# A change to a kernel

A Trainium2 kernel in raw Bass. Each change is traced through the code before it is run; then its result is given, and at the end why.

## The inputs

From the reference program:

~~~python
D_MODEL = 1024
BATCH = 1
SEQ = 256
DEPTH = 2
DEC_BATCH = 8
DEC_SEQ = 4
PAST_LEN = 2048
PAGE_SIZE = 128
N_META = 16
POOL_WINDOWS = (2, 4, 8, 16)
N_POOL_GROUPS = len(POOL_WINDOWS)
POOL_GROUP = D_MODEL // N_POOL_GROUPS
POOL_CTX = max(POOL_WINDOWS) - 1
CONV_WIDTH = 31
CONV_CTX = CONV_WIDTH - 1
D_FF = ((8 * D_MODEL // 3 + 255) // 256) * 256
N_EXPERTS = 8
TOP_K = 2
N_POOL_LAYERS = (DEPTH + 1) // 2
N_CONV_LAYERS = DEPTH // 2
DEEPNORM_ALPHA = float((2 * DEPTH) ** 0.25)
DEEPNORM_BETA = float((8 * DEPTH) ** -0.25)
LN_EPS = 1e-5
kernel_name = "hybrid_pool_conformer_deepnorm_moe_step"
_drawn_inputs = setup_inputs
def setup_inputs(seed: int = 0) -> dict:
    key = jax.random.key(seed)
    ks = jax.random.split(key, 32)
    n = lambda k, shape, s: jax.random.normal(k, shape, jnp.float32) * s
    D, F, E = D_MODEL, D_FF, N_EXPERTS
    NP, NC = N_POOL_LAYERS, N_CONV_LAYERS
    return {
        "x_prompt": n(ks[0], (BATCH, SEQ, D), 1.0),
        "x_sample": n(ks[1], (DEC_BATCH, DEC_SEQ, D), 1.0),
        "state_pool": n(ks[2], (NP, DEC_BATCH, POOL_CTX, D), 1.0),
        "state_conv": n(ks[3], (NC, DEC_BATCH, CONV_CTX, D), 0.5),
        "meta": n(ks[4], (N_META, D), 1.0),
        "pool_w": n(ks[5], (NP, N_POOL_GROUPS, POOL_GROUP, POOL_GROUP), DEEPNORM_BETA * POOL_GROUP ** -0.5),
        "pool_scale": 1.0 + n(ks[6], (NP, D), 0.1),
        "conv_w1": n(ks[7], (NC, D, 2 * D), D ** -0.5),
        "conv_b1": n(ks[8], (NC, 2 * D), 0.02),
        "conv_dw": n(ks[9], (NC, CONV_WIDTH, D), CONV_WIDTH ** -0.5),
        "conv_dw_b": n(ks[10], (NC, D), 0.02),
        "conv_ln_g": 1.0 + n(ks[11], (NC, D), 0.05),
        "conv_ln_b": n(ks[12], (NC, D), 0.02),
        "conv_w2": n(ks[13], (NC, D, D), DEEPNORM_BETA * D ** -0.5),
        "conv_b2": n(ks[14], (NC, D), 0.02),
        "ln_mix_g": 1.0 + n(ks[15], (DEPTH, D), 0.05),
        "ln_mix_b": n(ks[16], (DEPTH, D), 0.02),
        "ln_ffn_g": 1.0 + n(ks[17], (DEPTH, D), 0.05),
        "ln_ffn_b": n(ks[18], (DEPTH, D), 0.02),
        "ffn_w_gate": n(ks[19], (NP, D, F), D ** -0.5),
        "ffn_w_up": n(ks[20], (NP, D, F), D ** -0.5),
        "ffn_w_down": n(ks[21], (NP, F, D), DEEPNORM_BETA * F ** -0.5),
        "moe_router": n(ks[22], (NC, D, E), D ** -0.5),
        "moe_w_gate": n(ks[23], (NC, E, D, F), D ** -0.5),
        "moe_w_up": n(ks[24], (NC, E, D, F), D ** -0.5),
        "moe_w_down": n(ks[25], (NC, E, F, D), DEEPNORM_BETA * F ** -0.5),
    }
def setup_inputs(seed=0):
    import zlib
    import numpy as np
    out = dict(_drawn_inputs(seed))
    spreads = {}
    factors = {'conv_b1': 2.691,
     'conv_dw_b': 3.008,
     'conv_ln_g': 2.682,
     'conv_ln_b': 10.099,
     'conv_b2': 4.054}
    for name, (base, spread) in spreads.items():
        noise = np.random.default_rng([zlib.crc32(name.encode()), seed]).standard_normal(out[name].shape)
        drawn = base * np.exp(spread * noise) if base else spread * noise
        out[name] = __import__('jax').numpy.asarray(drawn.astype(out[name].dtype))
    for name, factor in factors.items():
        out[name] = (out[name] * factor).astype(out[name].dtype)
    return out
~~~

## The kernel

This version passes the check below. Parts that the changes do not touch are left out, as marked.

~~~python
from contextlib import ExitStack
import concourse.bass as bass
from concourse import mybir
F32 = mybir.dt.float32
F32R = mybir.dt.float32r
I32 = mybir.dt.int32
U32 = mybir.dt.uint32
ALU = mybir.AluOpType
ACT = mybir.ActivationFunctionType
AX = mybir.AxisListType
P = 128
RAW = 11
# ... lines 13 to 16 left out
def build_trunk(nc, x_prompt, x_sample, state_pool, state_conv, meta, pool_w, pool_scale, conv_w1,
# ... lines 18 to 21 left out
    D = x_prompt.shape[2]
    KC = D // P
    SEQ = x_prompt.shape[1]
    SB, ST_ = x_sample.shape[:2]
    META = meta.shape[0]
    PCTX = state_pool.shape[2]
    CCTX = state_conv.shape[2]
    TAPS = conv_dw.shape[1]
    F = ffn_w_gate.shape[2]
    E = moe_router.shape[2]
    NPR = META + SEQ
    NS = SB * ST_
    NT = NPR + NS
    NM = SEQ + NS
    ALPHA = float(4) ** 0.25
    HALF = D // 2
    TW = 256
    TR = 2
    NJ = F // TW
    FC = F // P
    IN_ROWS = (P, P, NT - 2 * P)
    OUT_ROWS = (P, P, NM - 2 * P)
# ... lines 44 to 47 left out
    NW2 = D // TW
    T_MOE = T_W2 + NW2
    TE = 3 * NJ
    assert TE % RAW == 0 and TE % SPLIT == 0
    with ExitStack() as ctx:
# ... lines 53 to 69 left out
        ident = const("ident", [P, P])
        mean_mat = const("mean_mat", [P, P])
        ones = const("ones", [P, P])
        before = const("before", [P, P])
        slot_no = const("slot_no", [P, P])
        vec = const("vec", [P, 104 + KC * TAPS])
        eps = const("eps", [P, 1])
        router = const("router", [P, KC, E])
        logits = const("logits", [P, 3, E])
# ... lines 79 to 81 left out
        prob = const("prob", [P, 3, 4])
        pick1 = const("pick1", [P, 3, E])
        pick2 = const("pick2", [P, 3, E])
        taken = const("taken", [P, 3, E])
        gate = const("gate", [P, 3, 1 + E])
        slot_of = const("slot_of", [P, 3, E + 1])
        most = const("most", [P, 1])
        most_i = const("most_i", [P, 1], I32)
# ... lines 90 to 101 left out
        zT = area("zT", [P, KC, NT], F32, 0)
# ... lines 103 to 117 left out
        vrows = at("vrows", [P, 3, P], F32, slot(10))
# ... lines 119 to 124 left out
        UP = CCTX + NPR
        UEXT = UP + SB * (CCTX + ST_)
# ... lines 127 to 142 left out
        acc = area("acc", [P, 3, D], F32, M0 + 24576)
# ... lines 144 to 151 left out
        sel_t = area("sel_t", [P, NM], F32R, M1 + 12288)
        g_row = area("g_row", [P, D], F32, M1 + 13440)
        b_row = area("b_row", [P, D], F32, M1 + 17536)
        yy_hi = area("yy_hi", [P, D], F32R, 0)
        yy_lo = area("yy_lo", [P, D], F32R, 4096)
        sel = area("sel", [P, 3, P], F32R, 8192)
        ps = [ctx.enter_context(nc.psum_tensor(f"bank{i}", [P, 512], F32)) for i in range(8)]
        def sem(name):
            return ctx.enter_context(nc.semaphore(name))
# ... lines 161 to 164 left out
        vec_landed = sem("vec_landed")
        router_landed = sem("router_landed")
# ... lines 167 to 172 left out
        tile_used = sem("tile_used")
        consts_ready = sem("consts_ready")
        ctx_zeroed = sem("ctx_zeroed")
        turned = sem("turned")
        evac_v = sem("evac_v")
        evac_a = sem("evac_a")
# ... lines 179 to 182 left out
        resid_ready = sem("resid_ready")
        scaled = sem("scaled")
        pooled = sem("pooled")
        z_done = sem("z_done")
        mean_done = sem("mean_done")
# ... lines 188 to 192 left out
        y_done = sem("y_done")
        gains_ready = sem("gains_ready")
        xhi_done = sem("xhi_done")
        xlo_done = sem("xlo_done")
# ... lines 197 to 200 left out
        down_done = sem("down_done")
# ... lines 202 to 211 left out
        prod_done = sem("prod_done")
        prod_used = sem("prod_used")
        routed = sem("routed")
        gap_ready = sem("gap_ready")
        exp_done = sem("exp_done")
# ... lines 217 to 222 stand in the diff
        gathered = sem("gathered")
        xg_hi_done = sem("xg_hi_done")
        xg_lo_done = sem("xg_lo_done")
        h_turned = sem("h_turned")
        ht_hi_done = sem("ht_hi_done")
# ... lines 228 to 231 left out
        yy_lo_done = sem("yy_lo_done")
# ... lines 233 to 240 left out
        V_SCALE, V_B1, V_DWB, V_CG, V_CB, V_B2, V_MG, V_MB, V_FG, V_FB, V_DW = (
            0, 8, 24, 32, 40, 48, 56, 72, 88, 96, 104)
        def v(col):
            return vec[:, col:col + 1]
# ... lines 245 to 249 left out
        uext_s = uext[:, :, UP:UEXT].rearrange("p c (j b) -> p c b j", b=SB)
        dw_cols = vec[:, V_DW:V_DW + KC * TAPS].rearrange("p (k c) -> p k c", c=KC)
        norms = [
            (lambda c: zT[:, c, :], NT, V_MG, V_MB),
            (lambda c: zT[:, c, :], NT, V_FG, V_FB),
# ... lines 255 to 263 stand in the diff
        T_CONVJ = N_IN
        T_UJ = T_CONVJ + len(CONV_JOBS)
        T_XJ = T_UJ + len(U_JOBS)
        A_IN = 5
        A_CONV = A_IN + len(CONV_JOBS)
        A_U = A_CONV + len(U_JOBS)
# ... lines 270 to 275 stand in the diff
        ACT_DIAGS = (5, 7)
        def diag_slot(j):
            return (T_W2 + j) % SPLIT
        block = ctx.enter_context(nc.Block())
        @block.sync
        def _(sp):
            def load(t, src, dst):
                if t >= RAW:
                    sp.wait_ge(split_ready, t - RAW + 1)
# ... lines 285 to 290 stand in the diff
            sp.dma_start(poolw[:], pool_w[0].rearrange("g (c p) e -> p g c e", p=P)).then_inc(poolw_landed, 16)
# ... lines 292 to 297 stand in the diff
                for k in range(2):
                    lo = k * D + i * TW
                    load(T_W1 + 2 * i + k, conv_w1[0, :, lo:lo + TW].rearrange("(c p) f -> p c f", p=P), wide)
            sp.wait_ge(jlo_done, NJ)
            for i in range(2):
                sp.dma_start(sconv[0:4 * CCTX, i, :],
# ... lines 304 to 306 left out
            def expert_tile(e, j):
# ... lines 308 to 314 left out
                if kind == 2:
                    src = moe_w_down[0].rearrange("e (j r) f -> (e j) r f", r=TW)[bass.ds(e * NJ + i, 1)]
# ... lines 317 to 319 left out
            def load_expert(n, e, j):
                t = T_MOE + j
                sp.wait_ge(split_ready, n * TE + (t - RAW + 1))
                src, dst = expert_tile(e, j) if j < TE else expert_tile((e + 1) % E, j - TE)
# ... lines 324 to 363 left out
        def _(pool):
# ... lines 365 to 384 left out
            for step in plan:
                j = int(step[1])
                if step[0] == "d":
                    q, k0, k1 = DIAGS[j]
                    if j < SPLIT:
                        pool.wait_ge(tile_used, T_W2 + j - SPLIT + 1)
# ... lines 391 to 393 left out
                    pool.tensor_tensor(out, ident[:].unsqueeze(1).to_broadcast([P, k1 - k0, P]),
                                       dw_lo[:, k0:k1, q - Q0:q - Q0 + 1].to_broadcast([P, k1 - k0, P]),
                                       ALU.mult).then_inc(diag_lo_done, 1)
                else:
                    if j == 0:
                        pool.wait_ge(u_done, KC)
                        pool.wait_ge(tile_used, T_W2)
# ... lines 401 to 406 left out
                    pool.tensor_tensor(prod[:, j % 2].rearrange("p (b t) k -> p b t k", b=SB), windows, taps,
                                       ALU.mult).then_inc(prod_done, 1)
            pool.wait_ge(var_done, 4)
            pool.memset(xn_hi[:, 2, :].bitcast(F32), 0.0).then_inc(ctx_zeroed, 1)
            pool.memset(xn_lo[:, 2, :].bitcast(F32), 0.0).then_inc(ctx_zeroed, 1)
        N_CONSTS = 10
        @block.scalar
        def _(act):
# ... lines 415 to 432 stand in the diff
                    if t >= SPLIT:
                        act.wait_ge(tile_used, t - SPLIT + 1)
                else:
                    act.wait_ge(raw_landed[t % RAW], n * (16 * TE // RAW) + 16 * (t // RAW + 1))
                    act.wait_ge(tile_used, n * TE + (t - SPLIT + 1))
                act.copy(w_hi[t % SPLIT][:], raw[t % RAW][:]).then_inc(hi_ready, 1)
            n_evac = 0
            for job, (i, half) in enumerate(IN_JOBS):
                c0 = half * 4
                src = ps[job % 8][:, :].rearrange("p (c n) -> p c n", c=4)
                if i == "pool":
                    act.wait_ge(turned, job + 1)
# ... lines 445 to 447 left out
                    last.then_inc(evac_a, 1)
                elif half == 1 and i in (0, 1):
                    act.wait_ge(turned, job + 1)
                    act.copy(pext[:, c0:c0 + 4, PCTX + P * i:PCTX + P * (i + 1)], src).then_inc(evac_a, 1)
                elif half == 1 and i == 2:
                    act.wait_ge(turned, job + 1)
# ... lines 454 to 469 left out
            def norm(L, following):
                z, n, g, b = norms[L]
                preload(ACT.Sqrt)
                for c in range(KC):
                    act.wait_ge(xc_done, KC * L + c + 1)
                    act.activation(sq[:, c, 0:n], z(c), ACT.Square).then_inc(sq_done, 1)
                act.wait_ge(var_done, L + 1)
                act.activation(rs[:, 0:n], ps[1][:, 0:n], ACT.Sqrt, bias=eps[:, 0:1]).then_inc(std_done, 1)
                preload(following)
# ... lines 479 to 515 left out
            for k, (i, half) in enumerate(CONV_JOBS):
                act.wait_ge(turned, T_CONVJ + k + 1)
                src = ps[2 + k][:, :].rearrange("p (c n) -> p c n", c=4)
# ... lines 519 to 565 left out
            for k, (part, half) in enumerate(U_JOBS):
                act.wait_ge(turned, T_UJ + k + 1)
                n = (CCTX, NS)[part]
                act.copy(unat[0:n, part, half * HALF:(half + 1) * HALF],
                         ps[U_BANKS[k]][0:n, :]).then_inc(evac_a, 1)
# ... lines 571 to 581 left out
            for c in range(KC):
                act.wait_ge(yg_done, KC * 3 + c + 1)
                act.activation(norms[3][0](c), norms[3][0](c), ACT.Identity,
                               bias=v(norms[3][3] + c)).then_inc(y_done, 1)
            for k, (i, half) in enumerate(X_JOBS):
                n = OUT_ROWS[i]
                act.wait_ge(turned, T_XJ + k + 1)
                if i == 2:
# ... lines 590 to 599 stand in the diff
                    act.wait_ge(gathered, 2 * g + (k + 1))
                    act.copy(xg_hi[:, 4 * k:4 * k + 4, :],
                             ps[1 + 2 * k][:, :].rearrange("p (c n) -> p c n", c=4)).then_inc(xg_hi_done, 1)
            def one_pass(r):
                xg_evac(r * RTOT)
                with act.Fori(0, E) as e:
                    n = r * E + e
                    t0 = n * TE
                    def silu(j, gate_tile):
                        act.wait_ge(tile_used, t0 + (T_MOE + gate_tile + 1))
                        act.wait_ge(h_done, n * NJ + (FC + j))
                        act.activation(sgn[:], ps[j % 2][:, 0:TW], ACT.Silu).then_inc(silu_done, 1)
                    def turn_evac(j):
                        act.wait_ge(h_turned, n * NJ + (j + 1))
# ... lines 614 to 631 left out
                    act.wait_ge(tile_used, t0 + (T_MOE + TE))
                    for k in range(2):
                        act.copy(yy_hi[:, k * HALF:(k + 1) * HALF], ps[6 + k][:, :]).then_inc(yy_hi_done, 1)
            one_pass(0)
            act.wait_ge(flag_ready, 1)
# ... lines 637 to 644 left out
            for i in range(3):
                n = OUT_ROWS[i]
                act.wait_ge(fin_recip, i + 1)
                act.activation(acc[0:n, i, :], acc[0:n, i, :], ACT.Identity, scale=std3[0:n, i:i + 1],
                               bias=shift3[0:n, i:i + 1]).then_inc(fin_norm, 1)
        @block.tensor
        def _(pe):
            pe.wait_ge(consts_ready, N_CONSTS)
# ... lines 653 to 671 stand in the diff
                    for c in range(4):
                        last = pe.transpose(dst[:, c, 0:n], xin[0:n, i, (c0 + c) * P:(c0 + c + 1) * P], ident[0:n, 0:n])
                last.then_inc(turned, 1)
# ... lines 675 to 691 stand in the diff
                        pe.wait_ge(z_done, Z_BEFORE[L] + 1)
# ... lines 693 to 699 stand in the diff
                last.then_inc(var_done, 1)
            def feature_block(banks, n, t, blocks, x_base=None):
                wh, wl = wide(w_hi[t % SPLIT]), wide(w_lo[t % SPLIT])
                for c in range(KC):
                    if x_base is not None:
                        pe.wait_ge(xlo_done, x_base + c + 1)
                    for bank, s in zip(banks, blocks):
                        cols = slice(s * P, (s + 1) * P)
# ... lines 708 to 712 left out
            for i in range(NJ):
                for kind in range(2):
# ... lines 715 to 723 left out
                    last.then_inc(tile_used, 1)
            pe.wait_ge(h_done, FC)
            for i in range(NJ):
# ... lines 727 to 729 left out
                wh, wl = tall(w_hi[t % SPLIT]), tall(w_lo[t % SPLIT])
                for s in range(TR):
                    for c in range(KC):
                        cols = slice(c * P, (c + 1) * P)
                        for k, (w, x) in enumerate(((wh, h_hi), (wh, h_lo), (wl, h_hi))):
# ... lines 735 to 743 stand in the diff
            for k, (i, half) in enumerate(CONV_JOBS):
                n = 4 * CCTX
                for c in range(4):
                    f = 4 * half + c
                    last = pe.transpose(ps[2 + k][:, c * P:c * P + n], sconv[0:n, i, f * P:(f + 1) * P], ident[0:n, 0:n])
                last.then_inc(turned, 1)
            pe.wait_ge(evac_a, A_CONV)
            for i in range(NW1 // 2):
                for kind in range(2):
# ... lines 753 to 761 left out
                    last.then_inc(tile_used, 1)
            pe.wait_ge(u_done, KC)
            for k, (part, half) in enumerate(U_JOBS):
                dst = ps[U_BANKS[k]]
                for c in range(4):
                    f = 4 * half + c
                    src = uext[:, f, UP - CCTX:UP] if part == 0 else uext[:, f, UP + CCTX * SB:UEXT]
                    n = (CCTX, NS)[part]
                    last = pe.transpose(dst[0:n, c * P:(c + 1) * P], src, ident[:])
                last.then_inc(turned, 1)
            for j, (q, k0, k1) in enumerate(DIAGS):
# ... lines 773 to 776 left out
                for k in range(k0, k1):
                    cols = slice((k - k0) * P, (k - k0 + 1) * P)
                    for m, (w, x) in enumerate(((w_hi, uc_hi), (w_hi, uc_lo), (w_lo, uc_hi))):
                        last = pe.matmul(ps[2 + c][:, 0:SEQ], w[diag_slot(j)][:, cols], x[:, c, k:k + SEQ],
                                         start=(k == 0 and m == 0), stop=(k == TAPS - 1 and m == 2))
                last.then_inc(diag_used, 1)
            pe.wait_ge(evac_a, A_U)
            norm(2)
# ... lines 785 to 803 stand in the diff
                    last = pe.transpose(ps[(3 + k) % 8][0:n, c * P:(c + 1) * P],
                                        zT[:, f, META + P * i:META + P * i + n], ident[:])
                last.then_inc(turned, 1)
            pe.wait_ge(mask_ready, 1)
# ... lines 808 to 819 stand in the diff
                    for c in range(4):
                        f = (4 * k + c) * P
                        for m in range(6):
                            x, i = (xn_hi, xn_lo)[m % 2], m // 2
                            last = pe.matmul(ps[1 + 2 * k][:, c * P:(c + 1) * P], x[:, i, f:f + P], sel[:, i, :],
                                             start=(m == 0), stop=(m == 5))
                    last.then_inc(gathered, 1)
            def scatter(y_count):
                pe.wait_ge(yy_lo_done, y_count)
                for k in range(6):
                    i, half = k // 2, k % 2
# ... lines 831 to 835 left out
            def one_pass(r):
                gather(r * RTOT)
                with pe.Fori(0, E) as e:
# ... lines 839 to 855 left out
                    def down(j, t):
# ... lines 857 to 859 left out
                        for s in range(TR):
                            for half in range(2):
                                cols = slice(half * HALF, (half + 1) * HALF)
# ... lines 863 to 911 left out
        def _(dve):
            steps = [0]
            def link(ins):
                steps[0] += 1
                ins.then_inc(dve_step, 1)
                dve.wait_ge(dve_step, steps[0])
            def lo(t, n=None):
                dve.wait_ge(hi_ready, t + 1 if n is None else n * TE + (t + 1))
                dve.tensor_tensor(w_lo[t % SPLIT][:], raw[t % RAW][:], w_hi[t % SPLIT][:],
                                  ALU.subtract).then_inc(split_ready, 1)
            for job, (i, half) in enumerate(IN_JOBS):
                src = ps[job % 8][:, :].rearrange("p (c n) -> p c n", c=4)
                if half == 0 and i in (0, 1):
                    dve.wait_ge(turned, job + 1)
                    dve.tensor_copy(pext[:, 0:4, PCTX + P * i:PCTX + P * (i + 1)], src).then_inc(evac_v, 1)
                elif half == 0 and i == 2:
                    dve.wait_ge(turned, job + 1)
                    dve.tensor_copy(pext[:, 0:4, PCTX + 2 * P:PCTX + NPR], src[:, :, 0:META])
                    for c in range(4):
                        last = dve.tensor_copy(pext_s[:, c, :, PCTX:PCTX + ST_],
                                               src[:, c, META:META + NS].rearrange("p (b j) -> p b j", b=SB))
                    last.then_inc(evac_v, 1)
# ... lines 934 to 945 stand in the diff
                cur, other, have = win_a, win_b, 2
                link(dve.tensor_tensor(cur[:, :, 1:PEXT], x[:, :, 1:PEXT], x[:, :, 0:PEXT - 1], ALU.add))
                while have < w:
                    lo_col = 2 * have - 1
                    link(dve.tensor_tensor(other[:, :, lo_col:PEXT], cur[:, :, lo_col:PEXT],
                                           cur[:, :, lo_col - have:PEXT - have], ALU.add))
# ... lines 952 to 955 left out
                for c in range(2):
                    link(dve.tensor_tensor(out[:, c, 0:w], cur[:, c, PCTX:PCTX + w], recip[:, 0:w], ALU.mult))
                    link(dve.tensor_tensor(out[:, c, 0:w], out[:, c, 0:w], x[:, c, PCTX:PCTX + w], ALU.subtract))
                    cur_s = cur[:, c, PCTX + NPR:PEXT].rearrange("p (b j) -> p b j", b=SB)[:, :, PCTX:PCTX + ST_]
                    last = dve.scalar_tensor_tensor(
# ... lines 961 to 973 stand in the diff
                    lo(T_W2)
                dve.wait_ge(mean_done, L + 1)
                dve.wait_ge(z_done, Z_BEFORE[L] + (KC if L != 2 else 1))
                if L == 2:
# ... lines 978 to 983 stand in the diff
                def low(c):
                    dve.wait_ge(xhi_done, KC * L + c + 1)
                    if L < 2:
                        dve.wait_ge(yg_done, KC * L + c + 1)
                        ins = dve.scalar_tensor_tensor(out=x_lo[:, c, 0:n], in0=z(c), scalar=v(b + c),
                                                       in1=x_hi[:, c, 0:n], op0=ALU.add, op1=ALU.subtract)
                    else:
                        ins = dve.tensor_tensor(x_lo[:, c, 0:n], z(c), x_hi[:, c, 0:n], ALU.subtract)
                    ins.then_inc(xlo_done, 1)
                for c in range(KC):
                    dve.scalar_tensor_tensor(out=z(c), in0=z(c), scalar=v(g + c), in1=rs[:, 0:n],
                                             op0=ALU.mult, op1=ALU.mult).then_inc(yg_done, 1)
                    if L < 3 and c >= 1:
                        low(c - 1)
                if L < 3:
                    low(KC - 1)
            dve.wait_ge(z_done, KC)
            dve.tensor_scalar(vec[:, V_SCALE:V_SCALE + KC], vec[:, V_MB:V_MB + KC], ALPHA, None, ALU.mult)
            dve.scalar_tensor_tensor(out=vec[:, V_B2:V_B2 + KC], in0=vec[:, V_FB:V_FB + KC], scalar=ALPHA,
                                     in1=vec[:, V_B2:V_B2 + KC], op0=ALU.mult, op1=ALU.add).then_inc(gains_ready, 1)
# ... lines 1004 to 1038 left out
            def convolve(pair, count):
                for _ in range(count):
                    for q in (2 * pair, 2 * pair + 1):
                        k = taps_done[q]
                        out, src = cacc[:, q, 0:SEQ], uext[:, q, META + k:META + k + SEQ]
                        if k == 0:
                            ins = dve.tensor_scalar(out, src, v(V_DW + q), v(V_DWB + q), ALU.mult, ALU.add)
                        else:
                            dve.wait_ge(conv_step, len(convolved) - convolved[::-1].index(q))
                            ins = dve.scalar_tensor_tensor(out=out, in0=src, scalar=v(V_DW + KC * k + q), in1=out,
# ... lines 1049 to 1052 left out
            for i in range(NW1 // 2):
# ... lines 1054 to 1060 left out
                for s in range(2):
                    q = 2 * i + s
                    dve.wait_ge(sig_done, q + 1)
                    src = ps[2 * (q % 4)]
# ... lines 1065 to 1071 left out
            for c in range(NPE):
                dve.wait_ge(uc_hi_done, c + 1)
                dve.tensor_tensor(uc_lo[:, c, :], uext[:, Q0 + c, META:META + UW], uc_hi[:, c, :],
                                  ALU.subtract).then_inc(uc_lo_done, 1)
            def sum_windows(c):
                dve.wait_ge(prod_done, c + 1)
                dve.tensor_reduce(cacc[:, c, SEQ:NM], prod[:, c % 2], AX.X, ALU.add).then_inc(prod_used, 1)
# ... lines 1079 to 1083 left out
            dve.tensor_tensor(cacc[:, :, SEQ:NM], cacc[:, :, SEQ:NM],
                              vec[:, V_DWB:V_DWB + KC].unsqueeze(2).to_broadcast([P, KC, NS]), ALU.add).then_inc(z_done, 1)
# ... lines 1086 to 1088 left out
            for i in range(NW2):
                lo(T_W2 + 2 + i)
                dve.wait_ge(tile_used, T_W2 + i + 1)
                for s in range(2):
                    q = 2 * i + s
                    dve.wait_ge(scaled, KC + q + 1)
                    dve.tensor_tensor(zT[:, q, META:NT], zT[:, q, META:NT], ps[q][:, 0:NM], ALU.add).then_inc(z_done, 1)
            norm(3)
# ... lines 1097 to 1103 stand in the diff
            link(last)
            for i in range(3):
                last = dve.max_index(top_i[:, i, :], top_v[:, i, :], logits[:, i, :])
            link(last)
            dve.tensor_tensor(prob[:, :, 0:1], top_v[:, :, 1:2], top_v[:, :, 0:1], ALU.subtract).then_inc(gap_ready, 1)
            link(dve.tensor_copy(top_f[:], top_i[:, :, 0:2]))
            for i in range(3):
                for k, pick in enumerate((pick1, pick2)):
                    last = dve.tensor_scalar(pick[:, i, :], slot_no[:, 0:E], top_f[:, i, k:k + 1], None, ALU.is_equal)
            link(last)
            for i in range(3):
# ... lines 1115 to 1151 stand in the diff
                if i == 2:
                    dve.wait_ge(ctx_zeroed, 4)
# ... lines 1154 to 1159 stand in the diff
                    n = OUT_ROWS[i]
                    cols = slice(half * HALF, (half + 1) * HALF)
                    dve.wait_ge(spread, done + (k + 1))
                    dve.scalar_tensor_tensor(out=acc[0:n, i, cols], in0=ps[SCATTER_BANKS[k]][0:n, :],
                                             scalar=gate[0:n, i, bass.ds(col, 1)], in1=acc[0:n, i, cols],
                                             op0=ALU.mult, op1=ALU.add).then_inc(summed, 1)
            def xg_low(g):
                for k in range(2):
                    dve.wait_ge(xg_hi_done, 2 * g + (k + 1))
                    dve.tensor_tensor(xg_lo[:, 4 * k:4 * k + 4, :],
                                      ps[1 + 2 * k][:, :].rearrange("p (c n) -> p c n", c=4),
                                      xg_hi[:, 4 * k:4 * k + 4, :], ALU.subtract).then_inc(xg_lo_done, 1)
            def one_pass(r):
                xg_low(r * RTOT)
                with dve.Fori(0, E) as e:
                    n = r * E + e
                    def mult(j, up_tile):
                        dve.wait_ge(silu_done, n * NJ + (FC + j + 1))
                        dve.wait_ge(tile_used, n * TE + (T_MOE + up_tile + 1))
                        dve.tensor_tensor(hn[:], sgn[:], ps[2 + j % 2][:, 0:TW], ALU.mult).then_inc(h_done, 1)
                    def turn_low(j):
                        dve.wait_ge(ht_hi_done, n * NJ + (j + 1))
                        dve.tensor_tensor(ht_lo[:], ps[4 + j % 2][:, 0:TR * P].rearrange("p (c n) -> p c n", c=TR),
                                          ht_hi[:], ALU.subtract).then_inc(ht_lo_done, 1)
# ... lines 1184 to 1186 left out
                    dve.wait_ge(h_done, n * NJ + (FC + 1))
                    add_scattered(e, r * SCAT + e * 6, range(4))
                    for j in range(1, NJ):
                        g = 3 * j - 1
                        lo(T_MOE + g + 2, n)
                        if j == 1:
                            add_scattered(e, r * SCAT + e * 6, range(4, 6))
                        turn_low(j - 1)
                        lo(T_MOE + g + 3, n)
                        mult(j, g + 1)
# ... lines 1197 to 1203 stand in the diff
                    for k in range(2):
                        dve.wait_ge(yy_hi_done, n * 2 + (k + 1))
                        cols = slice(k * HALF, (k + 1) * HALF)
                        dve.tensor_tensor(yy_lo[:, cols], ps[6 + k][:, :], yy_hi[:, cols],
                                          ALU.subtract).then_inc(yy_lo_done, 1)
                dve.wait_ge(yy_lo_done, (r * E + E) * 2 + 2)
                add_scattered(E, r * SCAT + 6 * E, range(6))
                dve.wait_ge(summed, r * SCAT + SCAT)
            dve.wait_ge(acc_ready, 6)
            one_pass(0)
            dve.wait_ge(flag_ready, 1)
            largest = dve.value_load(most_i[0:1, 0:1], min_val=0, max_val=NM)
            with dve.If(largest > P):
                with dve.Fori(1, 3) as r:
                    dve.wait_ge(gathered, r * (2 * RTOT))
# ... lines 1219 to 1225 stand in the diff
                for k in range(2):
                    last = dve.bn_stats(stats[0:n, i, k, :], acc[0:n, i, k * HALF:(k + 1) * HALF])
                link(last)
                dve.bn_aggr(mv[0:n, i, :], stats[0:n, i, :, :].rearrange("p a b -> p (a b)")).then_inc(fin_stats, 1)
            for i in range(3):
# ... lines 1231 to 1233 left out
                dve.scalar_tensor_tensor(out=shift3[0:n, i:i + 1], in0=mv[0:n, i, 0:1], scalar=-1.0,
                                         in1=std3[0:n, i:i + 1], op0=ALU.mult, op1=ALU.mult).then_inc(fin_recip, 1)
            dve.wait_ge(rows_landed, 32)
            for i in range(3):
                n = OUT_ROWS[i]
                dve.wait_ge(fin_norm, i + 1)
                dve.tensor_tensor(acc[0:n, i, :], acc[0:n, i, :], g_row[0:n, :], ALU.mult).then_inc(fin_g, 1)
                dve.wait_ge(fin_g, i + 1)
                dve.tensor_tensor(acc[0:n, i, :], acc[0:n, i, :], b_row[0:n, :], ALU.add).then_inc(fin_out, 1)
# ... lines 1243 to 1264 left out
~~~

## The check

Each version is built for the chip and then run in the instruction-level simulator with its race detector on. The run must end, and the outputs must be finite and agree with the reference within bounds. A version can fail by a data race, a semaphore race, a deadlock, NaN or inf, wrong values, a read of memory that it has not written, or a refusal by the build. The simulator fills memory that was never written with NaN and refuses most reads of bytes that still belong to an earlier tile.

## Change 1, to the kernel above

~~~diff
--- before.py
+++ after.py
@@ -217,6 +217,7 @@
         slots_moved = sem("slots_moved")
         mask_ready = sem("mask_ready")
         placed = sem("placed")
+        counted = sem("counted")
         flag_ready = sem("flag_ready")
         acc_ready = sem("acc_ready")
         sel_ready = sem("sel_ready")
@@ -255,9 +256,9 @@
             (lambda c: cacc[:, c, :], NM, V_CG, V_CB),
             (lambda c: zT[:, c, META:NT], NM, V_MG + KC, V_MB + KC),
         ]
-        IN_JOBS = [(i, half) for i in range(3) for half in range(2)] + [("pool", 0), ("pool", 1), ("vec", 0)]
-        VEC_JOB = len(IN_JOBS) - 1
-        N_IN = len(IN_JOBS)
+        IN_JOBS = [(i, half) for i in range(3) for half in range(2)] + [("pool", 0), ("pool", 1)]
+        VEC_BANK = 7
+        N_IN = len(IN_JOBS) + 1
         CONV_JOBS = [(i, half) for i in range(2) for half in range(2)]
         U_JOBS = [(part, half) for part in range(2) for half in range(2)]
         X_JOBS = [(i, half) for i in range(3) for half in range(2)]
@@ -270,6 +271,7 @@
         RTOT = E + 1
         SCAT = 6 * (E + 1)
         SCATTER_BANKS = (1, 4, 5, 3, 6, 7)
+        MEAN_AHEAD = 4
         U_BANKS = (6, 7, 0, 1)
         Z_BEFORE = (0, KC, 2 * KC, 2 * KC + 1)
         DIAGS = [(q, k0, min(k0 + 16, TAPS)) for q in range(Q0, KC) for k0 in (0, 16)]
@@ -285,6 +287,19 @@
                 elif t == FIRST_BORROWED:
                     sp.wait_ge(z_done, KC)
                 sp.dma_start(dst(raw[t % RAW]), src).then_inc(raw_landed[t % RAW], 16)
+            def load_vectors():
+                rows = [(pool_scale[0:1], 1), (conv_b1[0:1], 2), (conv_dw_b[0:1], 1), (conv_ln_g[0:1], 1),
+                        (conv_ln_b[0:1], 1), (conv_b2[0:1], 1), (ln_mix_g, 2), (ln_mix_b, 2),
+                        (ln_ffn_g[0:1], 1), (ln_ffn_b[0:1], 1)]
+                r0 = 0
+                for src, k in rows:
+                    sp.dma_start(vrows[r0:r0 + KC * k, 0, :],
+                                  src.rearrange("a (c p) -> (a c) p", p=P)).then_inc(vec_landed, 16)
+                    r0 += KC * k
+                dw_rows = conv_dw[0].rearrange("k (c p) -> (k c) p", p=P)
+                for i in range(2):
+                    sp.dma_start(vrows[0:124, 1 + i, :], dw_rows[124 * i:124 * i + 124, :]).then_inc(vec_landed, 16)
+                sp.dma_start(router[:], moe_router[0].rearrange("(c p) e -> p c e", p=P)).then_inc(router_landed, 16)
             sp.dma_start(xin[META:P, 0, :], x_prompt[0, 0:P - META, :]).then_inc(x_landed[0], 16)
             sp.dma_start(xin[:, 1, :], x_prompt[0, P - META:2 * P - META, :]).then_inc(x_landed[1], 16)
             sp.dma_start(xin[META:META + NS, 2, :], x_sample.rearrange("b t d -> (b t) d")).then_inc(x_landed[2], 16)
@@ -292,6 +307,8 @@
             for i in range(NJ):
                 for k, w in ((0, ffn_w_gate), (1, ffn_w_up)):
                     load(2 * i + k, w[0, :, i * TW:(i + 1) * TW].rearrange("(c p) f -> p c f", p=P), wide)
+                if i == 0:
+                    load_vectors()
             for i in range(NJ):
                 load(T_DOWN + i, ffn_w_down[0, i * TW:(i + 1) * TW, :].rearrange("(c p) f -> p c f", p=P), tall)
             for i in range(NW1 // 2):
@@ -415,18 +432,6 @@
             act.dma_start(xin[0:META, 0, :], meta).then_inc(x_landed[0], 16)
             act.dma_start(xin[0:META, 2, :], x_prompt[0, 2 * P - META:SEQ, :]).then_inc(x_landed[2], 16)
             act.dma_start(spool[0:SB * PCTX, :], state_pool[0].rearrange("b j d -> (b j) d")).then_inc(spool_landed, 16)
-            rows = [(pool_scale[0:1], 1), (conv_b1[0:1], 2), (conv_dw_b[0:1], 1), (conv_ln_g[0:1], 1),
-                    (conv_ln_b[0:1], 1), (conv_b2[0:1], 1), (ln_mix_g, 2), (ln_mix_b, 2),
-                    (ln_ffn_g[0:1], 1), (ln_ffn_b[0:1], 1)]
-            r0 = 0
-            for src, k in rows:
-                act.dma_start(vrows[r0:r0 + KC * k, 0, :],
-                              src.rearrange("a (c p) -> (a c) p", p=P)).then_inc(vec_landed, 16)
-                r0 += KC * k
-            dw_rows = conv_dw[0].rearrange("k (c p) -> (k c) p", p=P)
-            for i in range(2):
-                act.dma_start(vrows[0:124, 1 + i, :], dw_rows[124 * i:124 * i + 124, :]).then_inc(vec_landed, 16)
-            act.dma_start(router[:], moe_router[0].rearrange("(c p) e -> p c e", p=P)).then_inc(router_landed, 16)
             def hi(t, n=None):
                 if n is None:
                     act.wait_ge(raw_landed[t % RAW], 16 * (t // RAW + 1))
@@ -590,10 +595,14 @@
                     act.wait_ge(ctx_zeroed, 4)
                 cols = slice(half * HALF, (half + 1) * HALF)
                 act.copy(xn_hi[0:n, i, cols], ps[(3 + k) % 8][0:n, :]).then_inc(xhi_done, 1)
-                act.mul(acc[0:n, i, cols], ps[(3 + k) % 8][0:n, :], ALPHA).then_inc(acc_ready, 1)
             act.wait_ge(gap_ready, 1)
             act.activation(prob[:, :, 1:2], prob[:, :, 0:1], ACT.Exp).then_inc(exp_done, 1)
             preload(ACT.Silu)
+            for k, (i, half) in enumerate(X_JOBS):
+                n = OUT_ROWS[i]
+                act.wait_ge(xlo_done, 3 * KC + k + 1)
+                act.mul(acc[0:n, i, half * HALF:(half + 1) * HALF], ps[(3 + k) % 8][0:n, :],
+                        ALPHA).then_inc(acc_ready, 1)
             act.wait_ge(u_stored, 16 * (1 + ST_))
             def xg_evac(g):
                 for k in range(2):
@@ -653,19 +662,11 @@
             for job, (i, half) in enumerate(IN_JOBS):
                 c0 = half * 4
                 dst = ps[job % 8][:, :].rearrange("p (c n) -> p c n", c=4)
-                if job >= 8:
-                    pe.wait_ge(evac_v, job - 7)
                 if i == "pool":
                     pe.wait_ge(spool_landed, 16)
                     n = SB * PCTX
                     for c in range(4):
                         last = pe.transpose(dst[:, c, 0:n], spool[0:n, (c0 + c) * P:(c0 + c + 1) * P], ident[0:n, 0:n])
-                elif i == "vec":
-                    pe.wait_ge(vec_landed, 16 * 12)
-                    pe.transpose(ps[0][:, 0:104], vrows[0:104, 0, :], ident[0:104, 0:104])
-                    for k in range(2):
-                        last = pe.transpose(ps[0][:, 104 + 124 * k:228 + 124 * k], vrows[0:124, 1 + k, :],
-                                            ident[0:124, 0:124])
                 else:
                     pe.wait_ge(x_landed[i], 16 if i == 1 else 32)
                     n = IN_ROWS[i]
@@ -675,17 +676,23 @@
             pe.wait_ge(poolw_landed, 16)
             pe.wait_ge(evac_a, A_IN)
             for g in range(4):
+                if g == 3:
+                    pe.wait_ge(vec_landed, 16 * 12)
+                    pe.transpose(ps[VEC_BANK][:, 0:104], vrows[0:104, 0, :], ident[0:104, 0:104])
+                    for k in range(2):
+                        last = pe.transpose(ps[VEC_BANK][:, 104 + 124 * k:228 + 124 * k], vrows[0:124, 1 + k, :],
+                                            ident[0:124, 0:124])
+                    last.then_inc(turned, 1)
+                    pe.wait_ge(evac_v, 4)
                 pe.wait_ge(d_ready, g + 1)
                 for e in range(2):
                     for c in range(2):
                         last = pe.matmul(ps[2 * g + e][:, 0:NT], poolw[:, g, c, e * P:(e + 1) * P],
                                          dT[:, 2 * g + c, :], start=(c == 0), stop=(c == 1))
                     last.then_inc(pooled, 1)
-            def norm(L):
+            def mean_part(L, chunks):
                 z, n, g, b = norms[L]
-                if L == 1 or L == 3:
-                    pe.wait_ge(z_done, Z_BEFORE[L] + 2)
-                for c in range(KC):
+                for c in chunks:
                     if L != 2:
                         pe.wait_ge(z_done, Z_BEFORE[L] + c + 1)
                     elif c == 0:
@@ -693,7 +700,13 @@
                     elif c >= Q0:
                         pe.wait_ge(conv_out, c - Q0 + 1)
                     last = pe.matmul(ps[0][:, 0:n], mean_mat[:], z(c), start=(c == 0), stop=(c == KC - 1))
-                last.then_inc(mean_done, 1)
+                    if c == KC - 1:
+                        last.then_inc(mean_done, 1)
+            def norm(L):
+                z, n, g, b = norms[L]
+                mean_part(L, range((0, MEAN_AHEAD, 0, MEAN_AHEAD)[L], KC))
+                if L == 1 or L == 3:
+                    pe.wait_ge(z_done, Z_BEFORE[L] + 2)
                 for c in range(KC):
                     pe.wait_ge(sq_done, KC * L + c + 1)
                     last = pe.matmul(ps[1][:, 0:n], mean_mat[:], sq[:, c, 0:n], start=(c == 0), stop=(c == KC - 1))
@@ -735,9 +748,15 @@
                             last = pe.matmul(ps[c][:, 0:NT], w[:, s, cols], x[i % 2][:, s, :],
                                              start=(i == 0 and s == 0 and k == 0),
                                              stop=(i == NJ - 1 and s == TR - 1 and k == 2))
-                        if i == NJ - 1 and s == TR - 1 and c < KC - 1:
-                            last.then_inc(down_done, 1)
-                last.then_inc(tile_used, 1)
+                        if i == NJ - 1 and s == TR - 1:
+                            if c < KC - 1:
+                                last.then_inc(down_done, 1)
+                            else:
+                                last.then_inc(tile_used, 1)
+                            if c >= KC - MEAN_AHEAD:
+                                mean_part(1, [c - KC + MEAN_AHEAD])
+                if i < NJ - 1:
+                    last.then_inc(tile_used, 1)
             norm(1)
             pe.wait_ge(sconv_landed, 32)
             pe.wait_ge(z_done, 2 * KC)
@@ -785,19 +804,23 @@
             for i in range(NW2):
                 t = T_W2 + i
                 pe.wait_ge(split_ready, t + 1)
+                if i == NW2 - 1:
+                    mean_part(3, range(MEAN_AHEAD))
                 last = feature_block((ps[2 * i], ps[2 * i + 1]), NM, t, (0, 1), 2 * KC if i == 0 else None)
                 last.then_inc(tile_used, 1)
             norm(3)
             pe.wait_ge(router_landed, 16)
-            pe.wait_ge(y_done, 2 * KC)
             pe.wait_ge(z_done, Z_BEFORE[3] + KC)
-            for i in range(3):
-                n = OUT_ROWS[i]
-                for c in range(KC):
-                    last = pe.matmul(ps[2][0:n, i * E:(i + 1) * E], zT[:, c, META + P * i:META + P * i + n],
+            for c in range(KC):
+                pe.wait_ge(y_done, KC + c + 1)
+                for i in range(3):
+                    n = OUT_ROWS[i]
+                    last = pe.matmul(ps[i][0:n, 0:E], zT[:, c, META + P * i:META + P * i + n],
                                      router[:, c, :], start=(c == 0), stop=(c == KC - 1))
             last.then_inc(routed, 1)
             for k, (i, half) in enumerate(X_JOBS):
+                if k == 5:
+                    pe.wait_ge(gap_ready, 1)
                 n = OUT_ROWS[i]
                 for c in range(4):
                     f = 4 * half + c
@@ -808,12 +831,13 @@
             for i in range(3):
                 for k in range(i + 1):
                     n = OUT_ROWS[k]
-                    pe.matmul(ps[1][:, i * E:(i + 1) * E], (before if k == i else ones)[0:n, :], taken[0:n, k, :],
+                    last = pe.matmul(ps[1][:, i * E:(i + 1) * E], (before if k == i else ones)[0:n, :], taken[0:n, k, :],
                               start=(k == 0), stop=(k == i))
+            last.then_inc(placed, 1)
             for k in range(3):
                 n = OUT_ROWS[k]
                 last = pe.matmul(ps[1][:, 3 * E:4 * E], ones[0:n, :], taken[0:n, k, :], start=(k == 0), stop=(k == 2))
-            last.then_inc(placed, 1)
+            last.then_inc(counted, 1)
             def gather(g):
                 pe.wait_ge(sel_ready, g + 1)
                 for k in range(2):
@@ -934,12 +958,21 @@
             dve.wait_ge(consts_ready, N_CONSTS)
             link(dve.tensor_scalar(recip[:], slot_no[:, 0:16], 1.0, None, ALU.add))
             link(dve.reciprocal(recip[:], recip[:]))
-            dve.wait_ge(turned, VEC_JOB + 1)
-            dve.tensor_copy(vec[:], ps[0][:, 0:104 + KC * TAPS]).then_inc(evac_v, 1)
-            dve.wait_ge(evac_v, 4)
-            dve.wait_ge(evac_a, A_IN)
+            def residual(chunks):
+                for c in chunks:
+                    dve.wait_ge(pooled, c + 1)
+                    dve.scalar_tensor_tensor(out=zT[:, c, :], in0=ps[c][:, 0:NT], scalar=v(V_SCALE + c),
+                                             in1=zT[:, c, :], op0=ALU.mult, op1=ALU.add).then_inc(z_done, 1)
+            dve.wait_ge(evac_v, 3)
             dve.wait_ge(ctx_zeroed, 1)
             for g, w in enumerate(WINDOWS):
+                dve.wait_ge(evac_a, A_IN - 1 if g < 2 else A_IN)
+                if g == 3:
+                    dve.wait_ge(turned, N_IN)
+                    dve.tensor_copy(vec[:], ps[VEC_BANK][:, 0:104 + KC * TAPS]).then_inc(evac_v, 1)
+                    dve.wait_ge(evac_v, 4)
+                    dve.wait_ge(resid_ready, 1)
+                    residual(range(4))
                 x = pext[:, 2 * g:2 * g + 2, :]
                 if g:
                     dve.wait_ge(d_ready, g)
@@ -961,13 +994,9 @@
                         out=out[:, c, NPR:NT].rearrange("p (b j) -> p b j", b=SB), in0=cur_s, scalar=1.0 / w,
                         in1=pext_s[:, 2 * g + c, :, PCTX:PCTX + ST_], op0=ALU.mult, op1=ALU.subtract)
                 last.then_inc(d_ready, 1)
-            dve.wait_ge(resid_ready, 1)
-            for c in range(KC):
-                dve.wait_ge(pooled, c + 1)
-                dve.scalar_tensor_tensor(out=zT[:, c, :], in0=ps[c][:, 0:NT], scalar=v(V_SCALE + c), in1=zT[:, c, :],
-                                         op0=ALU.mult, op1=ALU.add).then_inc(z_done, 1)
+            residual((4, 5))
             lo(0)
-            lo(1)
+            residual((6, 7))
             def norm(L):
                 z, n, g, b = norms[L]
                 if L == 2:
@@ -978,6 +1007,8 @@
                     dve.wait_ge(conv_out, NPE)
                 for c in range(KC):
                     dve.tensor_tensor(z(c), z(c), ps[0][:, 0:n], ALU.subtract).then_inc(xc_done, 1)
+                if L == 0:
+                    lo(1)
                 dve.wait_ge(std_done, L + 1)
                 dve.wait_ge(xc_done, KC * (L + 1))
                 link(dve.reciprocal(rs[:, 0:n], rs[:, 0:n]))
@@ -1097,7 +1128,7 @@
             dve.wait_ge(routed, 1)
             for i in range(3):
                 n = OUT_ROWS[i]
-                last = dve.tensor_copy(logits[0:n, i, :], ps[2][0:n, i * E:(i + 1) * E])
+                last = dve.tensor_copy(logits[0:n, i, :], ps[i][0:n, 0:E])
             link(last)
             for i in range(3):
                 last = dve.max(top_v[:, i, :], logits[:, i, :])
@@ -1115,37 +1146,6 @@
                 n = OUT_ROWS[i]
                 last = dve.tensor_tensor(taken[0:n, i, :], pick1[0:n, i, :], pick2[0:n, i, :], ALU.add)
             last.then_inc(mask_ready, 1)
-            dve.wait_ge(exp_done, 1)
-            link(dve.tensor_scalar(prob[:, :, 2:3], prob[:, :, 1:2], 1.0, None, ALU.add))
-            link(dve.reciprocal(prob[:, :, 2:3], prob[:, :, 2:3]))
-            link(dve.tensor_tensor(prob[:, :, 3:4], prob[:, :, 1:2], prob[:, :, 2:3], ALU.mult))
-            for i in range(3):
-                last = dve.tensor_scalar(pick1[:, i, :], pick1[:, i, :], prob[:, i, 2:3], None, ALU.mult)
-            link(last)
-            for i in range(3):
-                n = OUT_ROWS[i]
-                last = dve.scalar_tensor_tensor(out=gate[0:n, i, 1:1 + E], in0=pick2[0:n, i, :],
-                                                scalar=prob[0:n, i, 3:4], in1=pick1[0:n, i, :],
-                                                op0=ALU.mult, op1=ALU.add)
-            link(last)
-            dve.wait_ge(placed, 1)
-            dve.wait_ge(mask_ready, 1)
-            for i in range(3):
-                last = dve.scalar_tensor_tensor(out=slot_of[:, i, 0:E], in0=ps[1][:, i * E:(i + 1) * E], scalar=1.0,
-                                                in1=taken[:, i, :], op0=ALU.add, op1=ALU.mult)
-            link(last)
-            link(dve.tensor_scalar(slot_of[:, :, 0:E], slot_of[:, :, 0:E], 1.0, None, ALU.subtract))
-            link(dve.tensor_reduce(most[:], ps[1][:, 3 * E:4 * E], AX.X, ALU.max))
-            dve.tensor_copy(most_i[:], most[:]).then_inc(flag_ready, 1)
-            def select(e, count):
-                for i in range(3):
-                    last = dve.tensor_scalar(sel[:, i, :], slot_no[:], slot_of[:, i, bass.ds(e, 1)], None, ALU.is_equal)
-                last.then_inc(sel_ready, 1)
-            dve.wait_ge(turned, T_XJ + len(X_JOBS))
-            select(0, 0)
-            dve.memset(sel_t[:].bitcast(F32), 0.0)
-            dve.memset(yy_hi[:].bitcast(F32), 0.0).then_inc(yy_lo_done, 1)
-            dve.memset(yy_lo[:].bitcast(F32), 0.0).then_inc(yy_lo_done, 1)
             for k, (i, half) in enumerate(X_JOBS):
                 n = OUT_ROWS[i]
                 dve.wait_ge(xhi_done, 3 * KC + k + 1)
@@ -1154,6 +1154,38 @@
                 cols = slice(half * HALF, (half + 1) * HALF)
                 dve.tensor_tensor(xn_lo[0:n, i, cols], ps[(3 + k) % 8][0:n, :], xn_hi[0:n, i, cols],
                                   ALU.subtract).then_inc(xlo_done, 1)
+            dve.wait_ge(placed, 1)
+            dve.wait_ge(mask_ready, 1)
+            for i in range(3):
+                last = dve.scalar_tensor_tensor(out=slot_of[:, i, 0:E], in0=ps[1][:, i * E:(i + 1) * E], scalar=1.0,
+                                                in1=taken[:, i, :], op0=ALU.add, op1=ALU.mult)
+            link(last)
+            link(dve.tensor_scalar(slot_of[:, :, 0:E], slot_of[:, :, 0:E], 1.0, None, ALU.subtract))
+            def select(e):
+                for i in range(3):
+                    last = dve.tensor_scalar(sel[:, i, :], slot_no[:], slot_of[:, i, bass.ds(e, 1)], None, ALU.is_equal)
+                last.then_inc(sel_ready, 1)
+            dve.wait_ge(turned, T_XJ + len(X_JOBS))
+            select(0)
+            dve.wait_ge(exp_done, 1)
+            link(dve.tensor_scalar(prob[:, :, 2:3], prob[:, :, 1:2], 1.0, None, ALU.add))
+            link(dve.reciprocal(prob[:, :, 2:3], prob[:, :, 2:3]))
+            link(dve.tensor_tensor(prob[:, :, 3:4], prob[:, :, 1:2], prob[:, :, 2:3], ALU.mult))
+            for i in range(3):
+                last = dve.tensor_scalar(pick1[:, i, :], pick1[:, i, :], prob[:, i, 2:3], None, ALU.mult)
+            link(last)
+            for i in range(3):
+                n = OUT_ROWS[i]
+                last = dve.scalar_tensor_tensor(out=gate[0:n, i, 1:1 + E], in0=pick2[0:n, i, :],
+                                                scalar=prob[0:n, i, 3:4], in1=pick1[0:n, i, :],
+                                                op0=ALU.mult, op1=ALU.add)
+            link(last)
+            dve.wait_ge(counted, 1)
+            link(dve.tensor_reduce(most[:], ps[1][:, 3 * E:4 * E], AX.X, ALU.max))
+            dve.tensor_copy(most_i[:], most[:]).then_inc(flag_ready, 1)
+            dve.memset(sel_t[:].bitcast(F32), 0.0)
+            dve.memset(yy_hi[:].bitcast(F32), 0.0).then_inc(yy_lo_done, 1)
+            dve.memset(yy_lo[:].bitcast(F32), 0.0).then_inc(yy_lo_done, 1)
             def add_scattered(col, done, halves):
                 for k in halves:
                     i, half = k // 2, k % 2
@@ -1197,7 +1229,7 @@
                         lo(T_MOE + g + 4, n)
                         if j == 2:
                             dve.wait_ge(sel_turned, n + 1)
-                            select(e + 1, 0)
+                            select(e + 1)
                     turn_low(NJ - 1)
                     xg_low(r * RTOT + e + 1)
                     lo(T_MOE + TE + 1, n)
@@ -1219,7 +1251,7 @@
                     dve.tensor_scalar(slot_of[:, :, 0:E], slot_of[:, :, 0:E], float(P), None,
                                       ALU.subtract).then_inc(slots_moved, 1)
                     dve.wait_ge(slots_moved, r)
-                    select(0, 0)
+                    select(0)
                     one_pass(r)
             for i in range(3):
                 n = OUT_ROWS[i]
~~~

### Trace

1. Hunks in order.
 - A new semaphore `counted`.
 - `IN_JOBS` loses `("vec", 0)`. `VEC_BANK = 7`, and `N_IN` is 8 + 1 = 9, as before.
 - `MEAN_AHEAD = 4`.
 - sync: `load_vectors()` fills `vrows` and `router` after tiles 0 and 1, and the scalar queue loses those DMAs.
 - scalar: the `acc` multiplies move behind Exp and the Silu preload, and wait on `xlo_done`.
 - tensor: the vec transposes move to `g == 3` in bank 7. `norm` is split into `mean_part` (bank 0), interleaved with the down and W2 tiles. Routing uses banks 0, 1, 2. X job 5 waits `gap_ready`. `placed` is split from `counted`.
 - vector: `residual` is split, and `lo(1)` moves. The logits copies read three banks. The `xn_lo` work comes before slots and `select(0)`. Gate and `most` (bank 1) come after `select(0)`.

2. Vector loads. The lists give 10 row DMAs and 2 tap DMAs, 12 × 16 = 192, equal to `pe.wait_ge(vec_landed, 16 * 12)`. `vrows` lies in `slot(10)`. The printed guard `sp.wait_ge(z_done, KC)` sits at `FIRST_BORROWED`, whose value is left out. If it is at least 2, the vectors are issued before that wait. `z_done` of 8 needs `pooled` of 8, which the tensor engine signals after the vec transposes, so the later refill of the slot follows the reads. This closes for any value from 2 to 10; the value itself is not printed.

3. Input jobs and pooling. Jobs 0..7 use banks 0..7. `evac_v` reaches 3 (jobs 0, 2, 4) and `evac_a` reaches 5 (jobs 1, 3, 5, 6, 7). Groups 0 and 1 read chunks 0..3 of `pext`, whose state half is job 6, the fourth `evac_a`, matching `A_IN - 1`. The vec transposes enter bank 7 after `evac_a` 5. `turned` becomes 9 = `N_IN`; the copy makes `evac_v` 4; the tensor engine waits for that before group 3 writes banks 6 and 7.
 Can the two engines block each other? At `g == 3` the vector engine needs `pooled` up to 4, from groups 0 and 1, which need only `d_ready` 2. Group 2 needs `d_ready` 3, already given. There is no cycle on these lines. The producer of `resid_ready` is left out.

4. `residual((4, 5))`, `lo(0)`, `residual((6, 7))`: `z_done` counts 5..8 in order. `lo(1)` follows the subtractions of norm 0, and `split_ready` still counts tile 0, then tile 1. Nothing printed between needs tile 1.

5. `mean_part(1, ...)` in the last down tile. At c = 4 chunk 0 is taken, with `z_done` ≥ 9; at c = 7 chunk 3, with `z_done` ≥ 12. Bank 0 finished accumulating at c = 0 with `down_done`, and the wait for 9 holds the new group until chunk 0 is in `zT`. `tile_used` for c = 7 is incremented before `mean_part(1, [3])`, and tiles other than the last keep theirs. The evacuation lines 1004 to 1038 are left out, but their signals `down_done` 1..7 and `tile_used` are unchanged in count. Bank 1 is guarded by `z_done` ≥ 10 before the squares.

6. `mean_part(3, range(4))` precedes W2 tile 3. It needs `z_done` 18..21, with `Z_BEFORE[3]` = 17. Those are q = 0..3 from tiles 0 and 1, each finished on the tensor engine earlier. Bank 0 belonged to q = 0, read before `z_done` 18; tile 3 uses banks 6 and 7. The vector loop reaches i = 1 without needing tile 3's completion. Closed.

7. Routing. Bank 0 was read by the norm-3 subtractions, bank 1 by Sqrt, and bank 2 by the zT add of q = 2. `y_done` ≥ 9 comes after the first two and `z_done` 25 after the third. Three banks hold three separate groups, so interleaving c and i clears no other group's bits. Logits are copied before `gap_ready`; X job 5 writes `(3 + 5) % 8` = bank 0 only after that. The slot matmuls into bank 1 follow `mask_ready`, also later than the logits copies.

8. Does the Exp order deadlock? The scalar engine does its six `xn_hi` copies, then Exp, then the multiplies, which wait `xlo_done` 25..30. The vector engine produces those six before `dve.wait_ge(exp_done, 1)`. No cycle. In-place reuse of `pick1` stays behind `taken` in the same chain.

9. Bank 1 after `select(0)`. The tensor engine puts counts in `ps[1][:, 3 * E:4 * E]`, columns 24..31, and increments `counted`. `gather(0)` begins with `pe.wait_ge(sel_ready, g + 1)`, that is 1, and its k = 0 trip writes `ps[1 + 2 * k]` = `ps[1]`. The c = 0 matmul covers columns 0..127, with `start=(m == 0)`. So columns 24..31 are overwritten.
 The reader is `link(dve.tensor_reduce(most[:], ps[1][:, 3 * E:4 * E], AX.X, ALU.max))`. Before the change it came ahead of `select`, so `sel_ready` covered it. Now `select(0)` increments `sel_ready` first; then follow the wait for `exp_done`, the gate chain, the wait for `counted`, and only then the reduce. `counted` orders the count matmuls before the read, but nothing printed orders the read before the gather.

10. Could another wait hold the gather? The call `one_pass(0)` on the tensor engine lies in left-out lines. The old order produced `xn_lo` after `select(0)`, so `sel_ready` alone never covered the gather's `xn_lo` operand; a wait such as one for `xlo_done` 30 would meet that need. In the new order all six `xn_lo` results precede `select(0)`, so such a wait no longer delays the gather past the reduce. A wait on `acc_ready` would not cover the reduce. A wait on `flag_ready` or `yy_lo_done` before the call would close it; none is printed there. The scalar and vector engines both take `flag_ready` after `one_pass(0)`.

11. On the printed lines bank 3 has a similar exposure. `act.mul` for X job 0 now reads `ps[3]` late, after Exp. On the printed lines `gather(0)` with k = 1 writes `ps[3]` behind `sel_ready` only. `dve.wait_ge(acc_ready, 6)` is on the vector queue after `select(0)`, so it does not order this. Formerly the multiply of job 0 preceded the copy of job 1, and thus `xlo_done` 26.

12. Is the overlap real in time? On the printed lines, after `select(0)` the gather can start at once, while the vector engine still has linked gate steps before its reduce. The Trainium skill's PSUM page says two engines on one bank and quadrant are not arbitrated: a collision raises an error and readers mostly get wrong data. Here the bytes overlap as well.

13. Weighing. The input, mean and routing moves close on their counts. The reduce of bank 1 against the first gather is unordered on the printed lines; bank 3 is a second case of the same kind. Only an unprinted tensor wait could rescue both. The forecast is that the race detector reports conflicting PSUM accesses at the first gather, before wrong values could be compared.

Verdict before the run: it fails with a data race (chance of passing: 17 in 100).

### Result

The version failed with a data race.

~~~text
PsumBankConflict: PSUM bank conflict (core 0): DVE READ(bank1) and the earlier PE WRITE(bank1) both use PSUM bank 1, partitions 0-31, and nothing orders them: the earlier instruction is PE instruction #2735 and engine DVE is only synchronized with PE instructions through #2733.
Prior Instruction I-5210 :  PE Matmult out=[dt.float32@bank1_set+24:[[512, 128], [1, 8]]] in=[dt.float32@taken_81_set+8:[[24, 128], [1, 8]], dt.float32@ones_68_set:[[128, 128], [1, 128]]] start_tensor_calc=False stop_tensor_calc=False tile_size=(128, 128) tile_position=(0, 0) 
Current Instruction I-8184 : DVE TensorScalarPtr wait:S[mask_ready]>=1 out=[dt.float32@slot_of_83_set:[[27, 128], [1, 8]]] in=[dt.float32@bank1_set:[[512, 128], [1, 8]], 1, dt.float32@taken_81_set:[[24, 128], [1, 8]]] op0=AluOpType.add reverse0=False op1=AluOpType.mult reverse1=False apply_transpose=False is_tensor_scalar_addr=False is_scalar_tensor_tensor=True is_tensor_tensor_scan=False negate_second_output=False 
~~~

## Trying a fix

The message pairs the DVE instruction that computes `slot_of` from bank 1, columns 0..7, with PE #2735, a count matmul into `bank1_set+24` reading `taken` at +8, so k = 1. DVE is synchronized only through #2733. The change put `placed` on the last slot matmul and `counted` after the three count matmuls, yet both results share `ps[1]`. The wait for `placed` therefore lets DVE read while PE still writes that bank; disjoint columns do not help. Step 9 found another conflict there: the late reduce against `gather(0)`. Step 11's bank 3 exposure also stands on the printed lines. Counts can take a bank used by neither slots nor gather. Bank 2 cures both, whereas an earlier `counted` wait leaves the reduce exposed. The first gather also needs the six `acc` multiplies finished.

~~~diff
--- before.py
+++ after.py
@@ -837,6 +837,7 @@
             for k in range(3):
                 n = OUT_ROWS[k]
-                last = pe.matmul(ps[1][:, 3 * E:4 * E], ones[0:n, :], taken[0:n, k, :], start=(k == 0), stop=(k == 2))
+                last = pe.matmul(ps[2][:, 0:E], ones[0:n, :], taken[0:n, k, :], start=(k == 0), stop=(k == 2))
             last.then_inc(counted, 1)
+            pe.wait_ge(acc_ready, 6)
             def gather(g):
                 pe.wait_ge(sel_ready, g + 1)
@@ -1182,5 +1183,5 @@
             link(last)
             dve.wait_ge(counted, 1)
-            link(dve.tensor_reduce(most[:], ps[1][:, 3 * E:4 * E], AX.X, ALU.max))
+            link(dve.tensor_reduce(most[:], ps[2][:, 0:E], AX.X, ALU.max))
             dve.tensor_copy(most_i[:], most[:]).then_inc(flag_ready, 1)
             dve.memset(sel_t[:].bitcast(F32), 0.0)
~~~

Bank 2's logits are copied before `mask_ready`, and its count reader waits `counted`; slots alone remain in bank 1, read before `sel_ready`. Waiting for `acc_ready` 6 protects bank 3 and the other X banks. Its multiplies need Exp and `xlo_done` 30, neither dependent on this wait, so no cycle appears. The first expert's bank 2 write likely follows an `xg_lo_done` wait, after the reduce. That left-out order and a hidden later fault are the remaining risks. Chance of passing: 78 in 100.

The patched version passed the check.

The run confirms that the patched version passes the check; the patched version was not run on a chip. Bank 2 cures the reported fault. The `acc_ready` wait was not tested alone and rests on a guess at left-out lines. "the six `acc` multiplies finished" is false: `gather(0)` writes banks 1 and 3, and only job 0's multiply reads bank 3.

## Why change 1 failed

What decides the case is the rule on the Trainium skill's PSUM page: two engines must be kept apart by bank and quadrant, not by address. A signal placed before later matmuls into the same bank does not cover them. Before the change `placed` sat on the last count matmul, so one wait covered slots and counts.

A run on the chip would be harmed if the two overlap: that page measures a collision error and mostly wrong reads for a TensorE write against a VectorE read in one bank and quadrant, disjoint columns included.

The trace in hindsight. The outcome was right by a wrong cause. Step 9 decided it, pairing the reduce with the first gather; it noted that "`counted` orders the count matmuls before the read" and never asked about the earlier `slot_of` read, which `placed` alone guards. Step 13 is false in "the race detector reports conflicting PSUM accesses at the first gather": the report came earlier, at the `slot_of` read. Step 11's "behind `sel_ready` only" rested on left-out lines; the patched version holds the gather for `acc_ready` 6. The reduce against the gather in bank 1 was not run, since the patched version moves that read to bank 2. Steps 2, 3, 5 and 10 also leaned on left-out lines, and so did step 12 in "the gather can start at once".

To carry over. When a completion signal is moved ahead of later matmuls into the same PSUM bank, check every access of another engine that waits on it, a read or a write, against those matmuls, by bank and quadrant rather than by column.
